# A change to a kernel

A Trainium2 kernel in raw Bass. Each change is traced through the code before it is run; then its result is given, and at the end why.

## The inputs

From the reference program:

~~~python
D_MODEL = 1024
BATCH = 1
SEQ = 256
DEPTH = 1
HEAD_DIM = 64
HEADS_PER_GROUP = 8
ATTN_GROUPS = ((128, 1), (512, 4), (2048, 16))
N_GROUPS = len(ATTN_GROUPS)
N_ATTN_HEADS = N_GROUPS * HEADS_PER_GROUP
ATTN_WIDTH = HEADS_PER_GROUP * HEAD_DIM
QKV_WIDTH = N_GROUPS * 3 * ATTN_WIDTH
BLOCK = 128
POOL_WINDOWS = (2, 4, 8, 16)
POOL_GROUPS = len(POOL_WINDOWS)
POOL_WIDTH = D_MODEL // 2
PGW = POOL_WIDTH // POOL_GROUPS
NUM_BUCKETS = 32
MAX_DISTANCE = 2048
EPS = 1e-6
SPLIT_SIZES = (QKV_WIDTH, ATTN_WIDTH, POOL_WIDTH, POOL_WIDTH, D_MODEL, D_MODEL)
SPLIT_POINTS = (QKV_WIDTH,
                QKV_WIDTH + ATTN_WIDTH,
                QKV_WIDTH + ATTN_WIDTH + POOL_WIDTH,
                QKV_WIDTH + ATTN_WIDTH + 2 * POOL_WIDTH,
                QKV_WIDTH + ATTN_WIDTH + 2 * POOL_WIDTH + D_MODEL)
IN_WIDTH = QKV_WIDTH + ATTN_WIDTH + 2 * POOL_WIDTH + 2 * D_MODEL
DEPTH_2 = 2
GRID_W = 64
CTX_LEN = 256
MIX_HALF = D_MODEL // 2
RET_HEADS = 4
def setup_inputs(seed=0):
    out = dict(first_inputs(seed))
    for name, value in second_inputs(seed + 1).items():
        if name != "x":
            out[name + "_2"] = value
    return out
def setup_inputs(seed=0):
    import zlib
    import numpy as np
    out = dict(_drawn_inputs(seed))
    spreads = {}
    factors = {'norm_g': 3.026,
     'b_ada': 8.0,
     'ev_gla_gk_b_2': 8.0,
     'ev_gla_norm_g_2': 28.425,
     'od_sink_2': 35.451}
    for name, (base, spread) in spreads.items():
        noise = np.random.default_rng([zlib.crc32(name.encode()), seed]).standard_normal(out[name].shape)
        drawn = base * np.exp(spread * noise) if base else spread * noise
        out[name] = __import__('jax').numpy.asarray(drawn.astype(out[name].dtype))
    for name, factor in factors.items():
        out[name] = (out[name] * factor).astype(out[name].dtype)
    return out
~~~

## The kernel

This version passes the check below. Parts that the changes do not touch are left out, as marked.

~~~python
import math
from contextlib import ExitStack
import numpy as np
import concourse.bass as bass
from concourse import mybir
P = 128
D = 1024
KT = D // P
S = 256
NT = S // P
HEADS, HD, GROUPS = 8, 64, 3
DILS = (1, 4, 16)
N_BACK = 128
BUCKETS, MAX_DIST = 32, 2048
POOL_WINDOWS = (2, 4, 8, 16)
RH, DK, DV = 4, 64, 128
RANK, TAU = 16, 16.0
# ... lines 18 to 22 left out
UC = 256
W_IN, EV_IN = 8192, 3104
HI, LO, LEAD, GSP, GSA, GSB = 4, 6, 3, 8, 3, 2
ROWS = {}
# ... lines 27 to 29 left out
    ROWS[_name] = _n
    _n += _len
NROWS = _n
NBIAS = 24 + 2 * 48
def constants():
# ... lines 35 to 65 left out
    hot = np.zeros((BUCKETS + 1, GROUPS, 384))
# ... lines 67 to 72 left out
        hot[b[ok], g, w[ok]] = 1
# ... lines 74 to 91 left out
def build(nc, a, out, cst, at, keep, scratch):
# ... lines 93 to 95 left out
    with ctx:
        sems = {}
        def sem(name):
            if name not in sems:
                sems[name] = ctx.enter_context(nc.semaphore(name))
            return sems[name]
# ... lines 102 to 109 left out
        vecT = sb("vecT", [P, NROWS])
        cvec = sb("cvec", [P, 3, KT])
        cwide = sb("cwide", [P, KT, 32])
        mod = sb("mod", [P, 24 + 4 * 48])
        aff = sb("aff", [P, 8, KT])
        ones = sb("ones", [P, P])
        cwide2 = sb("cwide2", [P, KT, 32])
        acc = sb("acc", [P, 512])
        biasT = sb("biasT", [P, NBIAS])
        stat = sb("stat", [P, 64])
# ... lines 120 to 123 left out
        bank = [ctx.enter_context(nc.psum_tensor(f"bank{i}", [P, 512], f32)) for i in range(8)]
# ... lines 125 to 129 left out
        A = ExitStack()
# ... lines 131 to 135 left out
        h_hi, h_lo = [sb(n, [P, KT, S], f32r, A) for n in ("h_hi", "h_lo")]
# ... lines 137 to 147 left out
        tr4 = [trA[i // 2][:, (i % 2) * S:(i % 2 + 1) * S] for i in range(4)]
        relb = rows_in[0:BUCKETS + 1, 1, 0, 0:GROUPS * HEADS]
        pw = prob[0][:, 0:512].rearrange("p (g e) -> p g e", g=4)
        with ExitStack() as e:
            xrow = sb("xrow", [P, NT, D], where=e)
            hot = sb("hot", [BUCKETS + 1, GROUPS, 384], where=e)
# ... lines 154 to 209 left out
        with ExitStack() as e:
# ... lines 211 to 228 left out
            edge_r = sb("edge_r", [P, NT * P], f32r, e)
            wst = sb("wst", [P, 2, 7, 2], where=e)
            prob1 = [sb(f"wprob{i}", [P, T], where=e) for i in range(3)]
            pT_hi, pT_lo = [flat(a_lo)[:, i * 2048:(i + 1) * 2048].rearrange("p (b g q) -> p b g q", b=4, g=4) for i in range(2)]
            o_hi, o_lo = [flat(a_hi)[:, i * 2048:(i + 1) * 2048].rearrange("p (k n) -> p k n", k=KT) for i in range(2)]
# ... lines 234 to 240 stand in the diff
        half_m = [flat(t)[:, 0:KT * S].rearrange("p (k n) -> p k n", k=KT) for t in (m_hi, m_lo)]
        B.close()
        def bf(w, n):
            return w[:, 0:n].bitcast(f32)
        def landing(u, n):
            return raw[u % LO][:, 0:n]
        def split_pair(u, n=KT * UC):
            return whi[u % HI][:, 0:n], wlo[u % LO][:, 0:n]
# ... lines 249 to 251 left out
        def add(w, c0, cols, banks, kt=KT, k0=0):
            units.append((block(w, k0, kt, c0, cols), kt, cols, banks))
        w_in = a["w_in"][0]
        ATT = GROUPS * 3 * 512
        for c0 in (ATT + 512, ATT + 768, ATT + 1024, ATT + 1280):
            add(w_in, c0, UC, 1)
        for c0 in range(0, ATT + 512, UC):
            add(w_in, c0, UC, 1)
        for c0 in range(ATT + 1536, W_IN, UC):
            add(w_in, c0, UC, 1)
        for w in ("w_pool_br", "w_attn_br"):
            for c0 in (0, 512):
                add(a[w][0], c0, 512, 2, kt=4)
# ... lines 265 to 268 left out
        U_EV = len(units)
# ... lines 270 to 286 left out
        for c0 in range(0, D, UC):
            add(qkv, c0, UC, 1)
        U_OD = len(units)
        for c0 in range(0, D, UC):
            add(a["od_w_out_2"][0], c0, UC, 1)
        U_M1 = len(units)
        for r in range(4):
            for j in range(4):
                add(a["mlp_w1_2"][1], 1024 * r + UC * j, UC, 1)
            for j in range(4):
                add(a["mlp_w2_2"][1], UC * j, UC, 1, k0=1024 * r)
        before = [0]
# ... lines 299 to 306 left out
                freed[u0 + j] = before[u0] + n + j + 1
        U_LAST = U_M0 + 28
        place[36, 0] = before[36]
        in_halves(U_EV, 4)
        in_halves(U_EVO, 4)
# ... lines 312 to 320 stand in the diff
        Q_B = PRE_Q + U_GATES
        def vslot(q):
            return pre[q % GSP] if q < PRE_Q else graw_a[(q - PRE_Q) % GSA] if q < Q_B else graw_b[q % GSB]
        steps = [(h2, qt) for h2 in range(HEADS // 2) for qt in range(NT)]
        A_BANK = ((2, 3), (4, 5))
        def rounds(n, e=0, j=0):
            return 6 * (n // 2) + 2 * (n % 2) + e * (n % 2 + 1) + j
        FILLS = 6
# ... lines 329 to 349 left out
        res_done, last_half, od_half = sem("res_done"), sem("last_half"), sem("od_half")
# ... lines 351 to 368 left out
            for i in range(min(4, b)):
                taken(eng, b - 1 - i)
        load_w, load_k, load_c, load_i, load_v, load_x, load_f = sem("load_w"), sem("load_k"), sem("load_c"), sem("load_i"), sem("load_v"), sem("load_x"), sem("load_f")
        raw_full = [sem(f"raw_full{i}") for i in range(LO)]
# ... lines 373 to 379 stand in the diff
        filled = sem("filled")
        tr_full, tr_tmp, tr_hi, tr_lo = sem("tr_full"), sem("tr_tmp"), sem("tr_hi"), sem("tr_lo")
        vchain = sem("vector_chain")
        vec_t, vec_c, cvec_done = sem("vec_t"), sem("vec_c"), sem("cvec_done")
        line_mm, line_done, line_out, strip_full = sem("line_mm"), sem("line_done"), sem("line_out"), [sem("strip_full0"), sem("strip_full1")]
        sq_sum, root, x_scaled = sem("sq_sum"), sem("root"), sem("x_scaled")
        mz_part = sem("mz_part")
        pool_mm, pool_ev, mz_tmp = sem("pool_mm"), sem("pool_ev"), sem("mz_tmp")
        at_s, at_mx, at_p, at_t, at_pt, at_pv, at_z = [sem(n) for n in ("at_s", "at_mx", "at_p", "at_t", "at_pt", "at_pv", "at_z")]
        merged, merged_hi, merged_lo = sem("merged"), sem("merged_hi"), sem("merged_lo")
        za_t, at_high, at_low = sem("za_t"), sem("at_high"), sem("at_low")
        rowb, rowb_done = sem("rowb"), sem("rowb_done")
        x_new = sem("x_new")
        load_ctx, load_gk, load_th, load_ln, load_cr = [sem(n) for n in ("load_ctx", "load_gk", "load_th", "load_ln", "load_cr")]
        z_mm, la_done, lg_done = sem("z_mm"), sem("la_done"), sem("lg_done")
        bc_mm, ex_done, qk_done, kt_mm, kir_done, kv_mm, kv_done, s_mm, sc_done, sp_done, o_mm, ss_done, gy_done = \
            [sem(n) for n in ("bc_mm", "ex_done", "qk_done", "kt_mm", "kir_done", "kv_mm", "kv_done", "s_mm",
                              "sc_done", "sp_done", "o_mm", "ss_done", "gy_done")]
        achain, y_scaled = sem("act_chain"), sem("y_scaled")
        q_wide, k_wide, zeroed = sem("q_wide"), sem("k_wide"), sem("zeroed")
        ey_t, ey_hi, ey_lo = sem("ey_t"), sem("ey_hi"), sem("ey_lo")
        ln_var, ln_root, ln_inv, ln_even, ln_odd = [sem(n) for n in ("ln_var", "ln_root", "ln_inv", "ln_even", "ln_odd")]
        sq_done, hid_hi, hid_lo = sem("sq_done"), sem("hid_hi"), sem("hid_lo")
        out_done = sem("out_done")
        load_sk, kq_t, kq_hi, kq_ev, vhi_done = [sem(n) for n in ("load_sk", "kq_t", "kq_hi", "kq_ev", "vhi_done")]
        wa_s, wa_max, wa_exp, wa_rc, wa_n, wa_t, wa_hi, wa_lo, wa_pv, wa_oh, wa_o = [
            sem(n) for n in ("wa_s", "wa_max", "wa_exp", "wa_rc", "wa_n", "wa_t", "wa_hi", "wa_lo", "wa_pv", "wa_oh", "wa_o")]
        wa_sx = sem("wa_sx")
# ... lines 408 to 410 left out
        anti_done = sem("anti_done")
# ... lines 412 to 426 left out
        loop_full = [sem(f"loop_full{i}") for i in range(LRING)]
# ... lines 428 to 431 left out
        def loop_acc(n):
            both = [acc[:, :], acc2]
            return both if len(vblocks[n][3]) == 2 else [both[(n + 1) % 2]]
        def load_quarter(eng, q):
            w, _b, n, _v = vblocks[q // 4]
            if q < PRE_Q:
                if q >= GSP:
                    eng.wait_ge(gemv_done, q - GSP + 1)
            else:
                ring = GSA if q < Q_B else GSB
                used = q - ring
                if used >= PRE_Q and q < Q_B and used % 4 < 3:
                    eng.wait_ge(sum_step, sums_to(used))
                elif q >= PRE_Q + ring:
                    eng.wait_ge(gemv_done, Q_B if q < Q_B + GSB and q >= Q_B else used + 1)
            eng.dma_start(vslot(q)[:, :, :], block(w, (q % 4) * 2 * P, 2, 512 * n, 512)).then_inc(gfull(q)[0], 16)
        @block_.sync
        def _(sp_):
# ... lines 450 to 452 left out
            def load(u):
                src, kt, cols, _ = units[u]
                if u >= LO:
                    sp_.wait_ge(tile_done, freed[u - LO])
                sp_.dma_start(landing(u, kt * cols).rearrange("p (k n) -> p k n", k=kt), src).then_inc(raw_full[u % LO], 16)
            for q in range(PRE_Q):
# ... lines 459 to 469 stand in the diff
                sp_.dma_start(gkw[d * RANK:(d + 1) * RANK, cs], a["ev_gla_gk_w_2"][0, d]).then_inc(load_gk, 16)
                sp_.dma_start(gkw[2 * RANK:2 * RANK + 1, cs], a["ev_gla_gk_b_2"][0, d:d + 1]).then_inc(load_gk, 16)
                th = a["ev_ret_theta_2"]
                sp_.dma_start(lgam[64 * d:64 * d + 64, 0:4],
                              bass.AP(tensor=th.tensor, offset=th.offset + 4 * d, ap=[[0, 64], [1, 4]])).then_inc(load_th, 16)
            for u in range(39, U_EVO):
                load(u)
            for u in range(U_EVO, U_EVO + LEAD + 1):
                load(u)
            sp_.wait_ge(o_mm, 2 * RH)
            sp_.dma_start(cres[:, :, :], a["ctx_2"][0].rearrange("(m p) n -> p m n", p=P)).then_inc(load_cr, 16)
            for u in range(U_EVO + LEAD + 1, U_M0):
                load(u)
            for u in range(U_M0, U_QKV + LEAD + 1):
                load(u)
            sk = a["od_sink_2"]
            sp_.dma_start(sink, bass.AP(tensor=sk.tensor, offset=sk.offset, ap=[[0, P], [1, QH]])).then_inc(load_sk, 16)
            for u in range(U_QKV + LEAD + 1, U_M1):
                load(u)
            for u in range(U_M1, len(units)):
                load(u)
            for m in range(NT):
                for half in range(2):
                    hs = slice(512 * half, 512 * half + 512)
# ... lines 494 to 498 left out
        def _(pool):
            pool.memset(cwide[:, :, :], 0.0).then_inc(filled, 1)
            pool.memset(cwide2[:, :, :], 0.0).then_inc(filled, 1)
            pool.memset(ones[:, :], 1.0).then_inc(filled, 1)
            pool.memset(relb, 1.0).then_inc(filled, 1)
            pool.memset(stat[:, 40:41], EPS_RMS).then_inc(filled, 1)
            pool.memset(stat[:, 41:42], EPS_LN).then_inc(filled, 1)
            pool.wait_ge(filled, FILLS)
            def load_q(q):
                load_quarter(pool, q)
            pool.wait_ge(gemv_done, 13)
# ... lines 510 to 513 left out
            pool.dma_start(parts.rearrange("h (v g w) -> h v g w", v=2, g=GROUPS), line[:, :, :, :]).then_inc(line_out, 16)
            for u in range(GSA + 1, U_GATES):
                load_q(PRE_Q + u)
                if u == U_POOL - 1:
                    pool.wait_ge(line_mm, 3)
# ... lines 519 to 525 left out
            for h in range(HEADS):
# ... lines 527 to 531 left out
                pool.dma_start(strip[e][:, :, :, :],
                               bass.AP(tensor=parts.tensor, offset=parts.offset + h * 2 * GROUPS * 384,
                                       ap=[[1, P], [GROUPS * 384, 2], [384, GROUPS], [1, 256]])).then_inc(strip_full[e], 16)
# ... lines 535 to 538 left out
            pool.memset(gkw[:, :], 0.0).then_inc(filled, 1)
            pool.memset(lrT[:, :], 1.0).then_inc(filled, 1)
# ... lines 541 to 546 left out
            pool.wait_ge(gemv_done, U_Q)
# ... lines 548 to 554 left out
            pool.wait_ge(vsum, loop_sums(4 * (len(vblocks) - B_LOOP) - 1))
# ... lines 556 to 567 left out
        def _(pe):
            def col_unit(u, hi, lo, T, b, part=(0, 9)):
                _, kt, cols, banks = units[u]
                wh, wl = [w.rearrange("p (k n) -> p k n", k=kt) for w in split_pair(u, kt * cols)]
                pe.wait_ge(lo_done, u + 1)
                per = 512 // T
                for n in range(part[0], min(part[1], cols // P)):
# ... lines 575 to 582 left out
                    if n % per == per - 1:
                        mm.then_inc(tile_done, 1)
            def row_unit(u, hi, lo, tiles, b, part=range(8)):
                _, kt, cols, banks = units[u]
                wh, wl = [w.rearrange("p (k n) -> p k n", k=kt) for w in split_pair(u, kt * cols)]
                pe.wait_ge(lo_done, u + 1)
                for i, m in enumerate(tiles):
# ... lines 590 to 599 left out
                    if i % 2 == 1:
                        mm.then_inc(tile_done, 1)
            def col_half(u, c0, hi, lo, b, part=(0, 1), t0=None):
                wh, wl = [w.rearrange("p (k n) -> p k n", k=KT) for w in split_pair(u)]
                pe.wait_ge(lo_done, u + 1)
                pe.wait_ge(free[bk(b)], nth(b))
                for n in part:
                    o = bank[bk(b)][:, n * S:(n + 1) * S]
                    for k in range(KT):
                        if t0 is not None and n == 0:
                            pe.wait_ge(tr_lo, t0 + k + 1)
# ... lines 611 to 613 left out
                if 1 in part:
                    mm.then_inc(tile_done, 1)
            def row_half(u, s, hi, lo, part=(0, 1), ready=None):
                b = place[u, s]
                wh, wl = [w.rearrange("p (k n) -> p k n", k=KT) for w in split_pair(u)]
                pe.wait_ge(lo_done, u + 1)
                pe.wait_ge(free[bk(b)], nth(b))
                for n in part:
                    o, ms = bank[bk(b)][:, n * UC:(n + 1) * UC], slice((2 * s + n) * P, (2 * s + n + 1) * P)
                    for k in range(KT):
                        if ready is not None and n == 0:
                            pe.wait_ge(ready[0], ready[1](k))
# ... lines 626 to 628 left out
                if 1 in part:
                    mm.then_inc(tile_done, 1)
            def turn_rows(rows):
                for k in range(KT):
# ... lines 633 to 635 left out
                    mm.then_inc(tr_full, 1)
# ... lines 637 to 640 left out
            def second_half(u0, call, hi, lo, blocks):
                row_half(u0, 1, hi, lo)
                row_half(u0 + 1, 1, hi, lo)
                pe.wait_ge(mod_done, blocks)
# ... lines 645 to 652 left out
            def gate_rows(cols, banks):
                for i, c in enumerate(cols):
                    for k in range(KT):
                        mm = nc.tensor.matmul(bank[banks[2 * i + k // 4]][:, (k % 4) * P:(k % 4 + 1) * P],
                                              spread(mod[:, c + k:c + k + 1], [[0, P]]), ident, start=True, stop=True)
                mm.then_inc(rowb, 1)
            pe.wait_ge(load_c, 16)
            pe.wait_ge(load_i, 16)
# ... lines 661 to 670 stand in the diff
                for kk in range(2):
                    for half in range(2):
                        j = 32 * (2 * kk + half)
                        mm = nc.tensor.matmul(o[j:j + 32, 0:256], cw[:, 2 * r + kk, :],
                                              vslot(q)[:, kk, 256 * half:256 * half + 256], start=(r == 0), stop=(r == 3))
                mm.then_inc(gemv_done, 1)
            def gemv_turn(n):
                pe.wait_ge(gemv_row, n + 1)
                vecs = vblocks[n][3]
                v0, nv = vecs[0][0], len(vecs)
                b, c0 = (7, 256) if n >= 10 else (6, 256 + 4 * n if n < 4 else 0)
                if n >= 4:
                    pe.wait_ge(mod_done, n)
                for s_ in range(2):
                    mm = nc.tensor.matmul(bank[b][:, c0 + s_:c0 + s_ + 4 * nv - 1:2],
                                          acc[:, (n % 2) * 256 + s_ * P:(n % 2) * 256 + (s_ + 1) * P],
                                          const("sel")[:, 2 * v0:2 * v0 + 2 * nv], start=True, stop=True)
                mm.then_inc(red_done, 1)
            def gemv_from_sums(n):
# ... lines 690 to 692 left out
                pe.wait_ge(gemv_row, n)
                pe.wait_ge(sum_step, sums_to(q - 1))
                for kk, t in enumerate(sums):
                    for half in range(2):
                        j = 32 * (2 * kk + half)
                        nc.tensor.matmul(bank[7][j:j + 32, 0:256], cwide[:, vblocks[n][3][kk][0], :], t[:, 256 * half:256 * half + 256],
# ... lines 699 to 705 left out
                mm.then_inc(gemv_done, 4)
            gq = [Q_B]
            def quarters(n):
                for _ in range(n):
                    gemv(gq[0])
                    gq[0] += 1
            pe.wait_ge(cvec_done, 1)
            for q in range(3):
                gemv(q)
# ... lines 715 to 761 stand in the diff
                if u >= 4 and u % 4 == 0:
                    if u > U_POOL:
                        pe.wait_ge(mz_tmp, 1)
                    gemv_turn(3 + u // 4)
                if u in SUMS_AT:
# ... lines 767 to 770 left out
                    gemv_from_sums(PRE_Q // 4 + SUMS_AT.index(u))
                if u == U_POOL:
                    pe.wait_ge(load_f, 32)
                    pe.wait_ge(line_done, 3)
                    pe.wait_ge(mod_done, 4 + U_POOL // 4)
# ... lines 776 to 844 left out
            pe.wait_ge(mod_done, 10)
# ... lines 846 to 884 left out
            def low_rank(s):
                b = place[U_EV, s]
                wh, wl = [w.rearrange("p (k n) -> p k n", k=KT) for w in split_pair(U_EV, KT * 2 * RANK)]
                pe.wait_ge(lo_done, U_EV + 1)
                pe.wait_ge(free[bk(b)], nth(b))
                for k in range(KT):
                    pe.wait_ge(tr_lo, EV_T0[s] + k + 1)
# ... lines 892 to 895 left out
                mm.then_inc(tile_done, 1)
# ... lines 897 to 1035 left out
            def evo_tile(j, ks):
                u, b = U_EVO + j, place[U_EVO + j, 0]
                wh, wl = [w.rearrange("p (k n) -> p k n", k=KT) for w in split_pair(u)]
                pe.wait_ge(lo_done, u + 1)
                for n in range(2):
                    for k in ks:
                        for i, (w, x) in enumerate(((wh, a_hi), (wh, a_lo), (wl, a_hi))):
                            mm = nc.tensor.matmul(bank[bk(b)][:, n * UC:(n + 1) * UC], x[:, k, n * P:(n + 1) * P], w[:, k, :],
                                                  start=(n == 0 and k == 4 and i == 0), stop=(k == 3 and i == 2),
                                                  skip_group_check=True)
                if 3 in ks:
                    mm.then_inc(tile_done, 1)
# ... lines 1048 to 1087 left out
            def mlp(u0, hi, lo, Tn, mh, ml, hid0, vecs, js, r, hid=None):
# ... lines 1089 to 1092 left out
                for j in js:
                    u, b = u0 + j, before[u0 + j]
                    wh, wl = [w.rearrange("p (k n) -> p k n", k=KT) for w in split_pair(u + 8 * r)]
                    pe.wait_ge(lo_done, u + 8 * r + 1)
                    n_out = 2 if j < 4 else tiles
                    per_bank = 512 // Tn if j < 4 else 2
                    if j == 4 and Tn == S:
                        pe.wait_ge(free[bk(b)], at(nth(b), per // 4))
                        for ks in (range(6), range(6, KT)):
                            for n in range(tiles):
                                ms = slice(n * P, (n + 1) * P)
# ... lines 1104 to 1110 left out
                        mm.then_inc(tile_done, 1)
                        continue
                    for n in range(n_out):
# ... lines 1114 to 1131 left out
                        if u + 8 * r == len(units) - 1:
                            mm.then_inc(last_half if n else tile_done, 1)
                        elif n % per_bank == per_bank - 1:
                            mm.then_inc(tile_done, 1)
                    if vecs and (r, j) in REDUCE:
                        loop_reduce(REDUCE[r, j])
            def loop_reduce(n):
                pe.wait_ge(vsum, loop_sums(4 * (n - B_LOOP) + 3))
                pe.wait_ge(mod_done, n)
# ... lines 1141 to 1144 left out
                mm.then_inc(red_done, 1)
# ... lines 1146 to 1173 left out
            def window_logits(n):
# ... lines 1175 to 1183 left out
                for e in range(2):
# ... lines 1185 to 1187 left out
                    nc.tensor.matmul(o[:, cut:cut + P], eye_r[:, :], edge_r[:, qt * P:(qt + 1) * P],
                                     start=False, stop=True, skip_group_check=True).then_inc(wa_s, 1)
# ... lines 1190 to 1254 left out
            wh, wl = [w.rearrange("p (k n) -> p k n", k=KT) for w in split_pair(U_M1 - 1)]
            b = before[U_M1 - 1]
            pe.wait_ge(lo_done, U_M1)
            pe.wait_ge(free[bk(b)], nth(b))
            pe.wait_ge(rowb_done, 6)
            for m, o in enumerate((bank[7], bank[bk(b)])):
# ... lines 1261 to 1264 left out
                mm.then_inc(tile_done if m else od_half, 1)
            for m in range(NT):
                normalised(pe, 4, m)
                for k in range(KT):
                    mm = nc.tensor.transpose(bank[4 + k // 2][:, (k % 2) * S + m * P:(k % 2) * S + (m + 1) * P],
                                             Y[:, m, k * P:(k + 1) * P], ident)
                    if m:
                        mm.then_inc(tr_full, 1)
# ... lines 1273 to 1278 left out
        def _(act):
            def split_hi(u):
                if u >= len(units):
                    return
                _, kt, cols, _b = units[u]
                act.wait_ge(raw_full[u % LO], 16 * (u // LO + 1))
                if u >= HI:
                    act.wait_ge(tile_done, freed[u - HI])
                nc.scalar.activation(split_pair(u, kt * cols)[0], landing(u, kt * cols), ACT.Copy).then_inc(hi_done, 1)
            def take(b):
                act.wait_ge(tile_done, b + 1)
                return bank[bk(b)]
            for name, rows, src in (("c_2", 8, a["c_2"]), ("c_ctx", 8, a["c_ctx_2"]),
                                    ("norm_g", 8, a["norm_g"]), ("pool_scale", 4, a["pool_scale"]),
# ... lines 1293 to 1295 left out
                act.dma_start(vrow[ROWS[name]:ROWS[name] + rows, :], v).then_inc(load_v, 16)
# ... lines 1297 to 1299 left out
            act.dma_start(hot[:, :, :], cst[0:BUCKETS + 1, at["hot"][0]:at["hot"][0] + GROUPS * 384]
                          .rearrange("p (g w) -> p g w", g=GROUPS)).then_inc(load_w, 16)
            act.wait_ge(filled, FILLS)
            act.dma_start(relb[0:BUCKETS, :], a["rel_bias"]).then_inc(load_w, 16)
            act.wait_ge(load_x, 16)
# ... lines 1305 to 1317 stand in the diff
            nc.scalar.activation(cvec[:, 1:3, :], vecT[:, c0:c0 + 16].rearrange("p (a b) -> p a b", a=2), ACT.Silu)\
# ... lines 1319 to 1339 stand in the diff
                    gemv_take(9)
                b = before[u]
                src = take(b)[:, :].rearrange("p (m n) -> p m n", m=2)
                if u < 2:
                    dst, f, kw = u_row[:, :, u * UC:(u + 1) * UC], ACT.Copy, {}
                elif u < 4:
                    dst, f, kw = zpT[:, 2 * (u - 2):2 * (u - 1), :], ACT.Silu, {}
                elif u < 22:
# ... lines 1348 to 1350 left out
                    if j < 2:
                        dst, f, kw = qT[:, g, 2 * j:2 * j + 2, :], ACT.Copy, {"scale": HD ** -0.5}
                    elif j < 4:
# ... lines 1354 to 1370 left out
            for n, (h2, qt) in enumerate(steps):
                W = P * (qt + 1)
                for e in range(2):
# ... lines 1374 to 1377 left out
                    last = nc.scalar.activation(prob[e][:, 0:(3 - qt) * W], bank[A_BANK[e][0]][:, 0:(3 - qt) * W], ACT.Exp,
                                                bias=stat[:, c + 2:c + 3], accum_out=stat[:, c + 4:c + 5])
                    if qt:
                        last = nc.scalar.activation(prob[e][:, 2 * W:3 * W], bank[A_BANK[e][1]][:, 0:W], ACT.Exp,
                                                    bias=stat[:, c + 2:c + 3], accum_out=stat[:, c + 5:c + 6])
# ... lines 1383 to 1398 left out
            act.wait_ge(tile_done, before[36])
            act.dma_start(crow[:, :, :], a["ctx_2"][0].rearrange("(m p) n -> p m n", p=P)).then_inc(load_ctx, 16)
            def affine_rows(t0, c0, scale, shift):
                def high(k):
                    act.wait_ge(tr_tmp, t0 + k + 1)
                    nc.scalar.activation(a_hi[:, k, c0:c0 + S], trh[k % 4], ACT.Copy).then_inc(tr_hi, 1)
                for k in range(KT):
                    act.wait_ge(tr_full, t0 + (k | 1) + 1)
                    if k >= 4:
                        act.wait_ge(tr_lo, t0 + k - 3)
                    nc.scalar.activation(trh[k % 4], bank[4 + k // 2][:, (k % 2) * S:(k % 2 + 1) * S], ACT.Identity,
                                         bias=shift(k), scale=scale(k)).then_inc(tr_tmp, 1)
# ... lines 1411 to 1416 left out
            act.wait_ge(aff_done, 2)
# ... lines 1418 to 1424 left out
            nc.scalar.activation(stat[:, 2:4], stat[:, 0:2], ACT.Sqrt, bias=stat[:, 40:41], scale=1.0 / D).then_inc(root, 1)
            link = Count()
            def step(ins):
                ins.then_inc(achain, 1)
                act.wait_ge(achain, link.up())
            split_hi(U_EV + LEAD)
            act.wait_ge(filled, FILLS + 2)
# ... lines 1432 to 1461 left out
            for i in range(TILES):
                nc.scalar.activation(la[:, i, :], la[:, i, :], ACT.Ln, bias=1.0).then_inc(lg_done, 1)
# ... lines 1464 to 1494 left out
            def gla_decays(h):
# ... lines 1496 to 1499 left out
                nc.scalar.activation(ex[0][:, :], b[:, :], ACT.Exp, scale=1.0 / TAU).then_inc(ex_done, 1)
                nc.scalar.activation(ex[1][:, :], b[:, :], ACT.Exp, scale=-1.0 / TAU).then_inc(ex_done, 1)
            def ret_decays():
                act.wait_ge(qk_done, RH)
                for h in range(RH):
                    for i in range(2):
                        nc.scalar.activation(ex[i][:, CH * h:CH * h + CH], const("pos"), ACT.Exp,
                                             scale=lgam[:, 4 + 4 * i + h:5 + 4 * i + h]).then_inc(ex_done, 1)
# ... lines 1508 to 1512 left out
            def head_states(hd):
# ... lines 1514 to 1520 left out
                fwd, bwd, both = slice(0, 64), slice(64, P), slice(0, P)
                for rows, c, dst in ((fwd, 0, 1), (bwd, 3, 2), (both, 1, None), (both, 2, None), (fwd, 3, None), (bwd, 0, None),
                                     (fwd, 4, None), (bwd, 7, None), (both, 5, None), (both, 6, None)):
                    to = kv[rows, c, :] if dst is None else sp[hd % 2][rows, dst, :]
                    nc.scalar.activation(to, bank[4 + c % 2][rows, (c // 2) * DV:(c // 2 + 1) * DV], ACT.Copy,
                                         scale=dec[rows, hd % RH, c:c + 1]).then_inc(kv_done, 1)
# ... lines 1527 to 1542 left out
            def gy_high(i):
                act.wait_ge(ey_t, i + 1)
                nc.scalar.activation(a_hi[:, 4 + i, :], bank[i % 2][:, :], ACT.Copy, scale=gg).then_inc(ey_hi, 1)
# ... lines 1546 to 1623 left out
            def norm_part(call, y0, r0):
                act.wait_ge(ln_var, call + 1)
                nc.scalar.activation(bna[:, y0:y0 + 2, 2], bna[:, y0:y0 + 2, 1], ACT.Sqrt, bias=stat[:, 41:42]).then_inc(ln_root, 1)
                act.wait_ge(ln_inv, call + 1)
                nc.scalar.activation(Y[:, y0 + 1, :], R[r0 + 1], ACT.Identity, bias=bna[:, y0 + 1, 4:5],
                                     scale=bna[:, y0 + 1, 3:4]).then_inc(ln_odd, 1)
            def tile_roots(after):
                for m in range(NT):
                    act.wait_ge(ln_var, after + m + 1)
                    nc.scalar.activation(bna[:, m:m + 1, 2], bna[:, m:m + 1, 1], ACT.Sqrt, bias=stat[:, 41:42]).then_inc(ln_root, 1)
            def affine_half(call, c0):
                g = LN_AFF[call]
                act.wait_ge(aff_done, 3 + LN_CALL.index(call - call % 2))
# ... lines 1637 to 1645 left out
            def hidden(bt, t, dst, src):
                act.wait_ge(tile_done, bt + 1)
# ... lines 1648 to 1669 left out
            def mlp(u0, Tn, mh, hid0, r, lead=8):
# ... lines 1671 to 1674 left out
                for j in range(8):
# ... lines 1676 to 1680 left out
                    if j == 0:
                        act.wait_ge(tile_done, at(before[u0], per))
                    for i in range(tn):
                        bt, t = before[u0 + j] + i, tn * j + i
                        act.wait_ge(tile_done, at(bt + 1, per))
# ... lines 1686 to 1776 left out
        def _(dve):
            chain = Count()
            def link(ins):
                ins.then_inc(vchain, 1)
                chain.up()
                dve.wait_ge(vchain, chain.at())
            def split_lo(u):
                if u >= len(units):
                    return
                _, kt, cols, _b = units[u]
                n = kt * cols
                dve.wait_ge(hi_done, u + 1)
                nc.vector.tensor_tensor(split_pair(u, n)[1], landing(u, n), bf(whi[u % HI], n), ALU.subtract).then_inc(lo_done, 1)
            def take(b):
                dve.wait_ge(tile_done, b + 1)
                return bank[bk(b)]
            def take_mod(n):
                dve.wait_ge(red_done, n + 1)
                b0 = vblocks[n][1]
                b, c0 = (7, 256) if n >= 10 else (6, 0)
                for i, (_cv, col) in enumerate(vblocks[n][3]):
                    last = nc.vector.tensor_tensor(mod[:, col:col + 4], bank[b][:, c0 + 4 * i:c0 + 4 * i + 4], biasT[:, b0:b0 + 4], ALU.add)
                last.then_inc(mod_done, 1)
            dve.wait_ge(filled, FILLS)
# ... lines 1801 to 1836 stand in the diff
                nc.vector.tensor_tensor(line[:, 1, g, :], LINE_BANK[g][0:HEADS, 0:384], line[:, 0, g, :].bitcast(f32),
                                        ALU.subtract).then_inc(line_done, 1)
            steps_of_sums = [0]
            def weighted_sums(q):
                n, r = divmod(q, 4)
                sums = sums_of(n)
                if r == 0:
                    dve.wait_ge(gemv_done, 4 * n)
                dve.wait_ge(gfull(q)[0], gfull(q)[1])
                for kk in range(2):
                    k = 2 * r + kk
                    for t, (v, _col) in zip(sums, vblocks[n][3]):
# ... lines 1849 to 1851 left out
                        else:
                            dve.wait_ge(sum_step, steps_of_sums[0] - len(sums) + 1)
                            last = nc.vector.scalar_tensor_tensor(out=t, in0=part, scalar=weight, in1=t, op0=ALU.mult, op1=ALU.add)
                        steps_of_sums[0] += 1
                        last.then_inc(sum_step, 1)
                assert steps_of_sums[0] == sums_to(q)
            dve.wait_ge(gemv_done, PRE_Q)
            dve.wait_ge(cvec_done, 2)
# ... lines 1860 to 1866 stand in the diff
                if u == 21:
                    weighted_sums(PRE_Q + 22)
                if 4 <= u < 22 and (u - 4) % 6 in (2, 3):
                    g, j = divmod(u - 4, 6)
                    nc.vector.tensor_copy(kT[:, g, 2 * j - 4:2 * j - 2, :], take(b)[:, :].rearrange("p (m n) -> p m n", m=2))\
# ... lines 1872 to 1874 left out
                if u == U_POOL:
                    all_taken(dve, 4)
                    s0 = ROWS["pool_scale"]
                    for g in range(4):
                        dve.wait_ge(pool_mm, 3 + g // 2)
                        last = nc.vector.scalar_tensor_tensor(
                            out=flat(u_row)[:, g * S:(g + 1) * S], in0=bank[6 if g < 2 else 4][:, (g % 2) * S:(g % 2 + 1) * S],
                            scalar=vecT[:, s0 + g:s0 + g + 1], in1=zpT[:, g, :], op0=ALU.mult, op1=ALU.mult)
# ... lines 1883 to 1886 left out
            def maximum(n, e):
# ... lines 1888 to 1890 left out
                last = nc.vector.tensor_reduce(stat[:, c:c + 1], bank[A_BANK[e][0]][:, 0:(3 - qt) * W], AX.X, ALU.max)
# ... lines 1892 to 1944 left out
            nc.vector.tensor_scalar(aff[:, 2, :], mod[:, M0 + 8:M0 + 16], 1.0, None, ALU.add).then_inc(aff_done, 1)
# ... lines 1946 to 1948 left out
            for i in range(4):
# ... lines 1950 to 1955 left out
                nc.vector.tensor_tensor(mg_sum[:, fs], flat(gaT)[:, fs], flat(gpT)[:, fs], ALU.add).then_inc(merged, 1)
# ... lines 1957 to 1965 left out
            def low_rows(t0, c0):
                for k in range(KT):
                    dve.wait_ge(tr_hi, t0 + k + 1)
                    nc.vector.tensor_tensor(a_lo[:, k, c0:c0 + S], trh[k % 4], a_hi[:, k, c0:c0 + S].bitcast(f32),
                                            ALU.subtract).then_inc(tr_lo, 1)
            for u in range(36, 40):
# ... lines 1972 to 1975 left out
                ins = nc.vector.tensor_tensor(tmpa[:, :, cs], v, spread(grow_a[:, cs], [[0, 2], [1, UC]]), ALU.mult)
                ins.then_inc(free[bk(b)], 1)
                taken(dve, b)
                nc.vector.tensor_tensor(xres[:, :, cs], xres[:, :, cs], tmpa[:, :, cs], ALU.add).then_inc(x_new, 1)
# ... lines 1980 to 2046 left out
            def head_scores(hd):
# ... lines 2048 to 2055 left out
                nc.vector.tensor_tensor(s_[:, :, :], s_[:, :, :], sc2[:, :, :], ALU.add).then_inc(sc_done, 1)
# ... lines 2057 to 2155 left out
            def add_gated(b, at, g, dst, cs, tmp, alpha=None):
# ... lines 2157 to 2160 left out
                if alpha is None:
                    nc.vector.tensor_tensor(dst[:, :, cs], dst[:, :, cs], tmp, ALU.add).then_inc(vchain, 1)
                else:
                    nc.vector.scalar_tensor_tensor(out=dst[:, :, cs], in0=dst[:, :, cs], scalar=alpha, in1=tmp,
                                                   op0=ALU.mult, op1=ALU.add).then_inc(vchain, 1)
# ... lines 2166 to 2184 left out
            def affine(call, k, sh, sc):
                rows = LN_AFF[call]
                g0, b0 = ROWS["ln_g"] + 8 * k, ROWS["ln_b"] + 8 * k
# ... lines 2188 to 2254 left out
            def tile_stats(src, g, m, alpha, b=None):
                cs, ms = slice(3 * UC, 4 * UC), slice(m * UC, (m + 1) * UC)
# ... lines 2257 to 2504 left out
~~~

## The check

Each version is built for the chip and then run in the instruction-level simulator with its race detector on. The run must end, and the outputs must be finite and agree with the reference within bounds. A version can fail by a data race, a semaphore race, a deadlock, NaN or inf, wrong values, a read of memory that it has not written, or a refusal by the build. The simulator fills memory that was never written with NaN and refuses most reads of bytes that still belong to an earlier tile.

## Change 1, to the kernel above

~~~diff
--- before.py
+++ after.py
@@ -234,7 +234,7 @@
             sink, nsink = stat[:, 44:60], stat[:, 24:40]
             prob1.append(Y[:, 2, 0:T])
             diag = [Y[:, 3, 2 * P * i:2 * P * (i + 1)].rearrange("p (e q) -> p e q", e=2) for i in range(2)]
-        X_BANK = [bank[b] for b in (4, 4, 5, 5, 2, 2, 3, 3)]
+        X_BANK = [bank[b] for b in (2, 2, 3, 3, 4, 4, 5, 5)]
         LINE_BANK = [bank[b] for b in (6, 4, 5)]
         R = [cres[:, i, :] for i in range(2)] + [xres[:, i, :] for i in range(2)]
         trh = [trB[i // 2][:, (i % 2) * S:(i % 2 + 1) * S] for i in range(4)]
@@ -312,9 +312,9 @@
         in_halves(U_M0, 3)
         in_halves(U_LAST, 4)
         in_halves(U_QKV, 2)
-        vblocks = [(a["w_ada"][0], 4 * n, n, [(0, 4 * n)]) for n in range(6)]
+        vblocks = [(a["w_ada"][0], 4 * n, n, [(0, 4 * n)]) for n in (0, 2, 1, 3, 4, 5)]
         M0, M0C, M1, M1C = 24, 72, 120, 168
-        PRE_Q = 16
+        PRE_Q, EARLY = 16, 3
         vblocks += [(a["w_mod_2"][0], 24 + 4 * n, n, [(1, M0 + 4 * n), (2, M0C + 4 * n)]) for n in range(12)]
         vblocks += [(a["w_mod_2"][1], 72 + 4 * n, n,
                      [(1, M1 + 4 * n)] + ([(2, M1C + 4 * n)] if n < 4 else [])) for n in range(12)]
@@ -373,7 +373,7 @@
         graw_full = [sem(f"graw_full{i}") for i in range(GSA + GSB)]
         pre_full = [sem(f"pre_full{i}") for i in range(GSP)]
         sum_step, pattern = sem("sum_step"), sem("pattern")
-        gemv_done, gemv_row, aff_done = sem("gemv_done"), sem("gemv_row"), sem("aff_done")
+        gemv_done, gemv_row, aff_done, aff_first = sem("gemv_done"), sem("gemv_row"), sem("aff_done"), sem("aff_first")
         hi_done, lo_done, tile_done = sem("hi_done"), sem("lo_done"), sem("tile_done")
         free = [sem(f"bank_free{i}") for i in range(4)]
         vsum, red_done, mod_done = sem("vsum"), sem("red_done"), sem("mod_done")
@@ -459,11 +459,8 @@
                 load_quarter(sp_, q)
                 if q == 1:
                     sp_.dma_start(xres[:, :, :], a["x"][0].rearrange("(m p) n -> p m n", p=P)).then_inc(load_x, 16)
-                if q in (10, 15):
-                    load({10: 0, 15: 1}[q])
-            load(2)
-            for u in range(LEAD, 39):
-                load(u)
+                for u in {3: (0,), 7: range(1, EARLY), PRE_Q - 1: range(EARLY, 39)}.get(q, ()):
+                    load(u)
             sp_.wait_ge(filled, FILLS + 1)
             for d in range(2):
                 cs = slice(d * RH * DK, (d + 1) * RH * DK)
@@ -661,10 +658,10 @@
             nc.tensor.transpose(bank[6][:, 0:8], vrow[0:8, :], ident[0:8, 0:8]).then_inc(vec_t, 1)
             def gemv(q):
                 n, r = divmod(q, 4)
-                o = bank[1 + 6 * (n % 2) if n < 4 else 7]
+                o = bank[7]
                 pe.wait_ge(gfull(q)[0], gfull(q)[1])
-                if r == 0 and n >= 2:
-                    pe.wait_ge(gemv_row, n - 1 if n < 4 else n)
+                if r == 0 and n:
+                    pe.wait_ge(gemv_row, n)
                 if r == 0 and n >= 11:
                     pe.wait_ge(mod_done, n)
                 cw = cwide if n < 4 else cwide2
@@ -715,47 +712,53 @@
             pe.wait_ge(load_v, 16 * 11)
             nc.tensor.transpose(bank[6][:, 0:NROWS], vrow, ident[0:NROWS, 0:NROWS])
             nc.tensor.transpose(bank[6][:, P:P + NBIAS], brow, ident[0:NBIAS, 0:NBIAS]).then_inc(vec_t, 1)
-            for q in range(3, 5):
-                gemv(q)
-            pe.wait_ge(vec_c, 1)
-            gemv_turn(0)
-            for q in range(5, 9):
-                gemv(q)
-            gemv_turn(1)
+            gemv(3)
             pe.wait_ge(x_scaled, 1)
             for k in range(KT):
                 for i in range(NT):
                     mm = nc.tensor.transpose(X_BANK[k][:, (k % 2) * S + i * P:(k % 2) * S + (i + 1) * P],
                                              xrow[:, i, k * P:(k + 1) * P], ident)
                 mm.then_inc(tr_full, 1)
-            pe.wait_ge(load_w, 32)
-            pe.wait_ge(filled, FILLS)
-            for q in range(9, PRE_Q):
+            for q in (4, 5):
+                gemv(q)
+            pe.wait_ge(vec_c, 1)
+            gemv_turn(0)
+            for q in (6, 7):
+                gemv(q)
+            gemv_turn(1)
+            def distance_line(g):
+                nc.tensor.matmul(LINE_BANK[g][0:HEADS, 0:384], relb[:, g * HEADS:(g + 1) * HEADS], hot[:, g, :],
+                                 start=True, stop=True).then_inc(line_mm, 1)
+            def unit_part(u, ks):
+                wh, wl = [w.rearrange("p (k n) -> p k n", k=KT) for w in split_pair(u)]
+                pe.wait_ge(lo_done, u + 1)
+                for k in ks:
+                    pe.wait_ge(tr_lo, k + 1)
+                    for n in range(NT):
+                        ns = slice(n * P, (n + 1) * P)
+                        for j, (w, x) in enumerate(((wh, h_hi), (wl, h_hi), (wh, h_lo))):
+                            stationary, moving = (x[:, k, ns], w[:, k, :]) if u < 2 else (w[:, k, ns], x[:, k, :])
+                            mm = nc.tensor.matmul(bank[u][:, n * UC:(n + 1) * UC], stationary, moving, skip_group_check=True,
+                                                  start=(k == 0 and j == 0 and n == 0), stop=(k == KT - 1 and j == 2))
+                if KT - 1 in ks:
+                    mm.then_inc(tile_done, 1)
+            for u in range(EARLY):
+                unit_part(u, range(4))
+            for q in range(8, PRE_Q):
                 gemv(q)
                 if q == 13:
                     gemv_turn(2)
             gemv_turn(3)
-            def distance_line(g):
-                nc.tensor.matmul(LINE_BANK[g][0:HEADS, 0:384], relb[:, g * HEADS:(g + 1) * HEADS], hot[:, g, :],
-                                 start=True, stop=True).then_inc(line_mm, 1)
-            pe.wait_ge(mod_done, 4)
-            distance_line(0)
-            pe.wait_ge(lo_done, 1)
-            wh, wl = [w.rearrange("p (k n) -> p k n", k=KT) for w in split_pair(0)]
-            for k in range(KT):
-                pe.wait_ge(tr_lo, k + 1)
-                for m in range(NT):
-                    ms = slice(m * P, (m + 1) * P)
-                    for j, (w, x) in enumerate(((wh, h_hi), (wl, h_hi), (wh, h_lo))):
-                        mm = nc.tensor.matmul(bank[0][:, m * UC:(m + 1) * UC], x[:, k, ms], w[:, k, :],
-                                              skip_group_check=True, start=(k == 0 and j == 0 and m == 0),
-                                              stop=(k == KT - 1 and j == 2))
-            mm.then_inc(tile_done, 1)
             for u in range(U_GATES):
-                if u == 0:
-                    distance_line(1)
-                    distance_line(2)
-                elif u == 1 or (u >= 4 and (u - 4) % 6 in (4, 5) and u < 22) or u >= 22:
+                if u < EARLY:
+                    unit_part(u, range(4, KT))
+                    if u == 0:
+                        pe.wait_ge(load_w, 32)
+                        pe.wait_ge(filled, FILLS)
+                        pe.wait_ge(mod_done, 4)
+                        for g in range(GROUPS):
+                            distance_line(g)
+                elif (u >= 4 and (u - 4) % 6 in (4, 5) and u < 22) or u >= 22:
                     row_unit(u, h_hi, h_lo, range(NT), before[u])
                 else:
                     col_unit(u, h_hi, h_lo, S, before[u])
@@ -1305,13 +1308,12 @@
             for m in range(NT):
                 nc.scalar.activation(flat(za), xres[:, m, :], ACT.Square, accum_out=stat[:, m:m + 1]).then_inc(sq_sum, 1)
                 act.wait_ge(sq_sum, m + 1)
-            act.wait_ge(vec_c, 3)
             nc.scalar.activation(stat[:, 2:4], stat[:, 0:2], ACT.Sqrt, bias=stat[:, 40:41], scale=1.0 / D).then_inc(root, 1)
             def gemv_take(n):
                 act.wait_ge(gemv_done, 4 * n + 4)
                 if n >= 2:
                     act.wait_ge(red_done, n - 1)
-                nc.scalar.activation(acc[:, (n % 2) * 256:(n % 2 + 1) * 256], bank[1 + 6 * (n % 2) if n < 4 else 7][:, 0:256],
+                nc.scalar.activation(acc[:, (n % 2) * 256:(n % 2 + 1) * 256], bank[7][:, 0:256],
                                      ACT.Copy).then_inc(gemv_row, 1)
             gemv_take(0)
             c0 = ROWS["c_2"]
@@ -1319,21 +1321,27 @@
                 .then_inc(cvec_done, 1)
             nc.scalar.activation(cwide2[:, :, 1:3].rearrange("p k v -> p v k"),
                                  vecT[:, c0:c0 + 16].rearrange("p (a b) -> p a b", a=2), ACT.Silu).then_inc(cvec_done, 1)
+            split_hi(0)
             gemv_take(1)
-            split_hi(0)
+            act.wait_ge(tr_full, KT)
+            def first_affine(ks):
+                for k in ks:
+                    if k >= 4:
+                        act.wait_ge(tr_lo, k - 3)
+                    nc.scalar.activation(tr4[k % 4], X_BANK[k][:, (k % 2) * S:(k % 2 + 1) * S], ACT.Identity,
+                                         bias=mod[:, k:k + 1], scale=aff[:, 0, k:k + 1]).then_inc(tr_tmp, 1)
+            act.wait_ge(aff_first, 1)
+            first_affine(range(4))
+            for u in range(1, EARLY):
+                split_hi(u)
             gemv_take(2)
             gemv_take(3)
-            act.wait_ge(tr_full, KT)
             act.wait_ge(aff_done, 1)
-            for k in range(KT):
-                if k >= 4:
-                    act.wait_ge(tr_lo, k - 3)
-                nc.scalar.activation(tr4[k % 4], X_BANK[k][:, (k % 2) * S:(k % 2 + 1) * S], ACT.Identity,
-                                     bias=mod[:, k:k + 1], scale=aff[:, 0, k:k + 1]).then_inc(tr_tmp, 1)
-            split_hi(1)
-            split_hi(2)
+            first_affine(range(4, KT))
+            split_hi(EARLY)
             for u in range(U_GATES):
-                split_hi(u + LEAD)
+                if u + LEAD > EARLY:
+                    split_hi(u + LEAD)
                 if u and u % 4 == 0:
                     gemv_take(3 + u // 4)
                 if u == U_GATES - 1:
@@ -1801,36 +1809,40 @@
             dve.wait_ge(vec_t, 1)
             nc.vector.tensor_copy(cwide[:, :, 0], bank[6][:, 0:8])
             nc.vector.tensor_copy(cvec[:, 0, :], bank[6][:, 0:8]).then_inc(cvec_done, 1)
-            dve.wait_ge(vec_t, 2)
-            link(nc.vector.tensor_copy(vecT[:, :], bank[6][:, 0:NROWS]))
-            nc.vector.tensor_copy(biasT[:, :], bank[6][:, P:P + NBIAS])
-            g0 = ROWS["norm_g"]
-            nc.vector.tensor_copy(aff[:, 0, :], vecT[:, g0:g0 + KT]).then_inc(vec_c, 1)
-            dve.wait_ge(vec_c, 1)
-            dve.wait_ge(filled, FILLS)
-            nc.vector.tensor_copy(stat[:, 42:43], stat[:, 40:41]).then_inc(vec_c, 2)
             dve.wait_ge(root, 1)
             link(nc.vector.reciprocal(stat[:, 4:6], stat[:, 2:4]))
             for m in range(NT):
                 last = nc.vector.tensor_scalar(xrow[:, m, :], xres[:, m, :], stat[:, 4 + m:5 + m], None, ALU.mult)
             last.then_inc(x_scaled, 1)
+            dve.wait_ge(vec_t, 2)
+            link(nc.vector.tensor_copy(vecT[:, :], bank[6][:, 0:NROWS]))
+            nc.vector.tensor_copy(biasT[:, :], bank[6][:, P:P + NBIAS])
+            g0 = ROWS["norm_g"]
+            link(nc.vector.tensor_copy(aff[:, 0, :], vecT[:, g0:g0 + KT]))
+            nc.vector.tensor_copy(stat[:, 42:43], stat[:, 40:41]).then_inc(vec_c, 3)
             split_lo(0)
-            dve.wait_ge(red_done, PRE_Q // 4)
-            nc.vector.tensor_tensor(mod[:, 0:16], bank[6][:, 256:272], biasT[:, 0:16], ALU.add).then_inc(mod_done, 4)
-            dve.wait_ge(mod_done, 4)
-            nc.vector.scalar_tensor_tensor(out=aff[:, 0, :], in0=mod[:, 8:16], scalar=1.0, in1=aff[:, 0, :],
-                                           op0=ALU.add, op1=ALU.mult).then_inc(aff_done, 1)
             def first_low(k):
                 dve.wait_ge(tr_hi, k + 1)
                 nc.vector.tensor_tensor(h_lo[:, k, :], tr4[k % 4], h_hi[:, k, :].bitcast(f32), ALU.subtract).then_inc(tr_lo, 1)
-            for k in range(KT):
-                dve.wait_ge(tr_tmp, k + 1)
-                nc.vector.tensor_copy(h_hi[:, k, :], tr4[k % 4]).then_inc(tr_hi, 1)
-                if k:
-                    first_low(k - 1)
-            first_low(KT - 1)
-            split_lo(1)
-            split_lo(2)
+            def first_mod(i, ready):
+                dve.wait_ge(red_done, 2 * i + 2)
+                ks = slice(4 * i, 4 * i + 4)
+                both = [v.rearrange("p (a b) -> p a b", a=2) for v in (mod[:, 0:16], bank[6][:, 256 + 8 * i:264 + 8 * i], biasT[:, 0:16])]
+                nc.vector.tensor_tensor(both[0][:, :, ks], both[1], both[2][:, :, ks], ALU.add).then_inc(mod_done, 2)
+                dve.wait_ge(mod_done, 2 * i + 2)
+                nc.vector.scalar_tensor_tensor(out=aff[:, 0, ks], in0=both[0][:, 1, ks], scalar=1.0, in1=aff[:, 0, ks],
+                                               op0=ALU.add, op1=ALU.mult).then_inc(ready, 1)
+                for k in range(4 * i, 4 * i + 4):
+                    dve.wait_ge(tr_tmp, k + 1)
+                    nc.vector.tensor_copy(h_hi[:, k, :], tr4[k % 4]).then_inc(tr_hi, 1)
+                    if k % 4:
+                        first_low(k - 1)
+                first_low(4 * i + 3)
+            first_mod(0, aff_first)
+            for u in range(1, EARLY):
+                split_lo(u)
+            first_mod(1, aff_done)
+            split_lo(EARLY)
             for g in range(GROUPS):
                 dve.wait_ge(line_mm, g + 1)
                 link(nc.vector.tensor_copy(line[:, 0, g, :], LINE_BANK[g][0:HEADS, 0:384]))
@@ -1860,7 +1872,8 @@
             link(nc.vector.tensor_copy(cwide[:, 0:3, 0], cwide[:, 0:3, 3]))
             nc.vector.tensor_copy(spread(cwide[:, 0, 0:1], [[33, 3]]), ones[:, 0:3]).then_inc(pattern, 1)
             for u in range(U_GATES):
-                split_lo(u + LEAD)
+                if u + LEAD > EARLY:
+                    split_lo(u + LEAD)
                 b = before[u]
                 if u < 22 and u % 4 < 3:
                     weighted_sums(PRE_Q + u)
~~~

### Trace

1. Hunks in order.
- `X_BANK`: k 0–3 now in banks 2 and 3, k 4–7 in banks 4 and 5.
- `vblocks`: the first six blocks go 0, 2, 1, 3, 4, 5; `EARLY = 3`.
- New semaphore `aff_first`.
- SP: unit 0 loads after quarter 3, units 1–2 after quarter 7, units 3–38 after quarter 15.
- `gemv`: bank 7 only, with one `gemv_row` wait.
- PE: X transposes move ahead; units 0–2 are split by `unit_part` into k 0–3 and k 4–7 in banks 0–2; distance lines move behind unit 0.
- ACT: `act.wait_ge(vec_c, 3)` goes; `gemv_take` reads bank 7; the affine splits into two halves; `split_hi` calls are reordered.
- DVE: x scaling moves ahead of the `vecT`/`biasT` copies; `vec_c` goes up by 3 at once; `first_mod` handles two halves.
- DVE loop: `split_lo` is skipped while `u + LEAD <= EARLY`.

2. Does the reordered `vblocks` put modulation columns in the right place? Turns 0 and 1 write bank 6 columns 256:260 (block 0, `mod` 0:4) and 260:264 (block 2, `mod` 8:12). `first_mod(0)` views `bank[6][:, 256:264]` as (2,4) and writes `mod` 0:4 and 8:12, with the same slices of `biasT`. For i=1, columns 264:272 hold blocks 1 and 3, which go to `mod` 4:8 and 12:16. The mapping holds, and each operand is one PSUM input plus one SBUF input.

3. Can SP stall? Quarters 0–7 have no wait with `GSP = 8`. Quarter 8 waits `gemv_done` 1 and quarter 15 waits 8. Units 0–5 need no wait (`LO = 6`). `gemv` 0–7 need only quarters 0–7, vectors, x and `gemv_row` 1, so `gemv_done` 8 can be reached without quarters 8–15.

4. Single bank 7: can `gemv(4)` overwrite block 0's sums before they are read? `if r == 0 and n: pe.wait_ge(gemv_row, n)` makes it wait for `gemv_take(0)`'s read to complete; block 3 waits `gemv_row` 3 likewise. The two halves of `acc` are guarded by `act.wait_ge(red_done, n - 1)` for n=2 and 3. This is ordered.

5. Bank 2 holds X for k=0 and 1 and then unit 2. The first `unit_part(0, range(4))` waits `tr_lo` up to 4. `tr_lo` 4 needs `tr_hi` 4, which needs `tr_tmp` 4, hence ACT has read banks 2 and 3. Unit 2 comes later on PE, whose matmuls complete in program order according to the Trainium skill's tensor-engine page. Unit 3 in bank 3 is later still. Banks 4 and 5 are written by the distance lines only after unit 0's second part waits `tr_lo` 8, past every affine read.

6. Accumulation: each early unit starts only at `k == 0 and j == 0 and n == 0`. The Trainium skill's PSUM page says that flag clears the bits of the whole bank, so n=1 first overwrites and then adds. Units 0, 1 and 2 sit in separate banks; the gemv starts between the parts touch bank 7 and the turns touch bank 6. The partial sums survive.

7. Bank 6: may a turn write while DVE reads? `gemv_turn(0)` waits `vec_c` 1. That increment is on the `stat` copy behind the `vecT` and `biasT` copies, with a linked wait on the `aff` copy between, so both bank reads precede it in the DVE queue. `first_mod(0)` reads after `red_done` 2, and PE reaches turn 2 only after `tr_lo` 4, which follows that read. `first_mod(1)` reads after `red_done` 4, and `distance_line(0)` waits `mod_done` 4. No collision follows.

8. Wait cycles: PE raises `vec_t` to 2 before it waits `x_scaled`; DVE needs `filled`, `vec_t` 1 and `root` for `x_scaled`; ACT needs `filled` and x for `root`. Then ACT does `split_hi(0)`, which lets DVE's `split_lo(0)` pass; `gemv_take(1)` needs `gemv_done` 8, and PE then turns 0 and 1. `first_mod(0)` raises `aff_first`, the first affine half runs, and then `split_hi(1)`, `split_hi(2)` and `split_lo(1)`, `split_lo(2)`. PE takes the three first parts, gemv 8–15, and the second half follows. With `LEAD = 3` the loop skips only `u = 0`, so each split is done once. No cycle appears.

9. The removed ACT wait. `act.wait_ge(vec_c, 3)` stood before the `Sqrt`. For the `Sqrt` itself, the bias `stat[:, 40:41]` comes from Pool's memset, and ACT's earlier `act.wait_ge(filled, FILLS)` closes that. What else did the wait cover? Just after `gemv_take(0)` ACT runs `nc.scalar.activation(cvec[:, 1:3, :], vecT[:, c0:c0 + 16]...)` and then the `cwide2` activation from the same columns. `vecT` is written by DVE: `link(nc.vector.tensor_copy(vecT[:, :], bank[6][:, 0:NROWS]))`.

10. Does another wait order that write before the ACT read? ACT's waits between `root` and the read are those of `gemv_take(0)`: `act.wait_ge(gemv_done, 4)`, and nothing for n=0 on `red_done`. `gemv_done` 4 comes from `gemv(3)`. On PE that follows the vector transposes (`vec_t` 2) and precedes `pe.wait_ge(x_scaled, 1)` and `pe.wait_ge(vec_c, 1)`. Its inputs are `cwide` column 0, from the first `vec_t` copies, and quarter 3. So `gemv_done` 4 does not imply the `vecT` copy, only the transposes into bank 6 that feed it.

11. Does DVE's order give it by another way? DVE waits `root`, raised by ACT just before, then does a reciprocal and two 1024-column scalings, and only then the `vecT` copy. `root` orders ACT before DVE, not the reverse. If quarters 0–3 have landed, ACT may read `vecT` while DVE is still scaling. The first ACT wait that depends on the copy is `gemv_take(2)`'s `red_done` 1 or `aff_first`, both after the two activations. The printed lines are contiguous here, so no omitted wait can stand between.

12. Effect: `vecT` columns `c_2` and `c_ctx` are read with no order against their write. If the read comes first, the bytes are unwritten and the check fails by a read of memory that the version has not written; if it comes later, the values are right, but the pair is still unordered and the race detector has grounds to report it.

13. Weighing: banks, slots, splits and counts close. The lost `vec_c` wait is unordered on every schedule; an actual early read of unwritten bytes depends on DMA timing. The forecast is a data race on `vecT` between the DVE copy and the ACT `Silu` reads, with an unwritten read as the lesser possibility.

Verdict before the run: it fails with a data race (chance of passing: 4 in 100).

### Result

The version failed with a data race.

~~~text
RaceCondition: Single-core race (core 0)
READ(vecT) without proper synchronization with prior op WRITE(vecT) which is DVE instruction #6, but this READ is only synchronized with DVE instructions through #2.
Prior Instruction I-12849 : DVE TensorCopy wait:S[vec_t]>=2 out=[dt.float32@vecT_set:[[109, 128], [1, 109]]] in=[dt.float32@bank6_set:[[512, 128], [1, 109]]]  update:S[vector_chain]++1
Current Instruction I-11226 : ACT Activation out=[dt.float32@cvec_set+8:[[24, 128], [1, 16]]] in=[dt.float32@vecT_set+8:[[109, 128], [1, 16]], 0, 1, 0] func=ActivationFunctionType.Silu  update:S[cvec_done]++1
~~~

## Trying a fix

Steps 9 to 11 found it: the message's WRITE is DVE's `vecT` copy, #6, and its READ is ACT's first `Silu`, ordered only through DVE #2. The deleted `vec_c` wait must return after `root`; at its old place before `Sqrt` it would now close a cycle.

~~~diff
--- before.py
+++ after.py
@@ -1317,4 +1317,5 @@
                                      ACT.Copy).then_inc(gemv_row, 1)
             gemv_take(0)
+            act.wait_ge(vec_c, 3)
             c0 = ROWS["c_2"]
             nc.scalar.activation(cvec[:, 1:3, :], vecT[:, c0:c0 + 16].rearrange("p (a b) -> p a b", a=2), ACT.Silu)\
~~~

`vec_c` reaches 3 only after the linked `vecT` copy, so both `Silu` reads are ordered. No cycle arises: DVE needs `root` and `vec_t` 2, ACT has raised `root` by then, and PE raises `vec_t` before `gemv(3)`. `gemv_row` 1 is raised before the wait, so `gemv(4)` can go on; `split_hi(0)` comes later, but `vec_c` precedes `split_lo(0)`. The remaining risk is another race hidden by the first, perhaps at lines left out. Chance of passing: 83 in 100.

The patched version passed the check.

The pass confirms that the restored wait orders both `Silu` reads; the patched version was not run on a chip. It cures the fault and gives up only that those reads, and `split_hi(0)` behind them, may run ahead of DVE's copies. "must return after `root`" is too strong: the two `Silu` activations could instead move behind `gemv_take(1)`, whose `gemv_done` 8 follows PE's `vec_c` wait (not run).

## Why change 1 failed

Before the change, `act.wait_ge(vec_c, 3)` ahead of the `Sqrt` kept ACT from passing until DVE's `vecT` copy was done, so it covered the later `Silu` reads too.

The rule comes from the Trainium skill's overview: engines run in parallel and order only through semaphores. A chip could therefore read stale `vecT`, depending on timing (not run).

The trace in hindsight. The forecast was right, and its cause is the one reported. Steps 9 to 11 decided it.

Step 11 has one false claim: "The first ACT wait that depends on the copy is `gemv_take(2)`'s `red_done` 1 or `aff_first`". It is `gemv_take(1)`'s `gemv_done` 8, because PE issues gemv 6 and 7 after `pe.wait_ge(vec_c, 1)`. That wait too stands after the two `Silu` activations, so the finding holds.

Step 8 has the same order wrong where it says of `gemv_done` 8 that "PE then turns 0 and 1": PE issues `gemv_turn(0)` before gemv 6 and 7, and only `gemv_turn(1)` comes after them. No cycle follows from that, because turn 0 needs only `vec_c` 1 and `gemv_row` 1.

Step 5's "unit 3 in bank 3" rests on left-out bank mapping. The patched version differs from the failing one only by the wait, so the rest of the change (banks, splits, waits) passed in the simulator along with it. The unwritten read of step 12 was not seen: in the failing run's message the WRITE is the prior instruction.

To carry over. When a wait is removed or the producer it names is moved behind another semaphore, list every later read or write that the wait protected, on that engine and on engines that wait for it, not only the next instruction, and trace what the remaining waits carry.
